# A change to a kernel

A Trainium2 kernel in raw Bass. Each change is traced through the code before it is run; then its result is given, and at the end why.

## The inputs

From the reference program:

~~~python
D_MODEL = 1024
BATCH = 1
SEQ = 1024
DEPTH = 1
DEC_BATCH = 8
DEC_SEQ = 16
PAST_LEN = 256
CHUNK = 64
D_RNN = D_MODEL
RNN_HEADS = 16
RNN_HEAD_DIM = D_RNN // RNN_HEADS
CONV_WIDTH = 4
RG_C = 8.0
D_SGU = D_MODEL
SGU_HEADS = 8
SGU_HEAD_DIM = D_SGU // SGU_HEADS
SGU_CHUNK = 128
D_FF = 2816
D_IN = 2 * D_RNN + 2 * D_SGU + 2 * D_MODEL
N_MOD = 9
EPS = 1e-6
kernel_name = 'hybrid_rglru_sgu_stream_step'
_drawn_inputs = setup_inputs
def setup_inputs(seed: int = 0) -> dict:
    key = jax.random.key(seed)
    ks = iter(jax.random.split(key, 48))
    def nrm(shape, scale):
        return jax.random.normal(next(ks), shape, jnp.float32) * scale
    L, D = DEPTH, D_MODEL
    inp = {}
    inp['x_prompt'] = nrm((BATCH, SEQ, D), 1.0)
    inp['x_sample'] = nrm((DEC_BATCH, DEC_SEQ, D), 1.0)
    inp['cache_conv'] = nrm((L, DEC_BATCH, CONV_WIDTH - 1, D_RNN), 1.0)
    inp['state_rglru'] = nrm((L, DEC_BATCH, D_RNN), 0.5)
    inp['c_prompt'] = nrm((BATCH, D), 1.0)
    inp['c_sample'] = nrm((DEC_BATCH, D), 1.0)
    inp['w_ada_final'] = nrm((D, 2 * D), 0.5 * D ** -0.5)
    inp['b_ada_final'] = nrm((2 * D,), 0.01)
    inp['g_final'] = 1.0 + nrm((D,), 0.02)
    inp['w_ada'] = nrm((L, D, N_MOD * D), 0.5 * D ** -0.5)
    inp['b_ada'] = nrm((L, N_MOD * D), 0.01)
    inp['g_ffn1'] = 1.0 + nrm((L, D), 0.02)
    inp['w_ffn1_gate'] = nrm((L, D, D_FF), D ** -0.5)
    inp['w_ffn1_up'] = nrm((L, D, D_FF), D ** -0.5)
    inp['w_ffn1_down'] = nrm((L, D_FF, D), D_FF ** -0.5)
    inp['g_mix'] = 1.0 + nrm((L, D), 0.02)
    inp['w_in'] = nrm((L, D, D_IN), D ** -0.5)
    inp['w_conv'] = nrm((L, CONV_WIDTH, D_RNN), CONV_WIDTH ** -0.5)
    inp['b_conv'] = nrm((L, D_RNN), 0.01)
    inp['w_rg_a'] = nrm((L, RNN_HEADS, RNN_HEAD_DIM, RNN_HEAD_DIM), RNN_HEAD_DIM ** -0.5)
    inp['b_rg_a'] = nrm((L, D_RNN), 0.01)
    inp['w_rg_x'] = nrm((L, RNN_HEADS, RNN_HEAD_DIM, RNN_HEAD_DIM), RNN_HEAD_DIM ** -0.5)
    inp['b_rg_x'] = nrm((L, D_RNN), 0.01)
    a_c = jax.random.uniform(next(ks), (L, D_RNN), jnp.float32, minval=0.9, maxval=0.999)
    s = a_c ** (1.0 / RG_C)
    inp['rg_lambda'] = jnp.log(s) - jnp.log1p(-s)
    inp['ln_v_g'] = 1.0 + nrm((L, D_SGU), 0.02)
    inp['ln_v_b'] = nrm((L, D_SGU), 0.01)
    inp['w_spatial'] = nrm((L, SGU_HEADS, SGU_CHUNK, SGU_CHUNK), SGU_CHUNK ** -0.5)
    inp['b_spatial'] = 1.0 + nrm((L, SGU_HEADS, SGU_CHUNK), 0.02)
    inp['w_out'] = nrm((L, D, D), D ** -0.5)
    inp['g_ffn2'] = 1.0 + nrm((L, D), 0.02)
    inp['w_ffn2_gate'] = nrm((L, D, D_FF), D ** -0.5)
    inp['w_ffn2_up'] = nrm((L, D, D_FF), D ** -0.5)
    inp['w_ffn2_down'] = nrm((L, D_FF, D), D_FF ** -0.5)
    return inp
def setup_inputs(seed=0):
    import zlib
    import numpy as np
    out = dict(_drawn_inputs(seed))
    spreads = {}
    factors = {'b_ada_final': 4.344,
     'g_final': 27.879,
     'g_ffn1': 8.0,
     'b_rg_a': 31.585,
     'b_rg_x': 8.0,
     'ln_v_g': 23.375,
     'ln_v_b': 45.931,
     'b_spatial': 198.806,
     'g_ffn2': 23.647}
    for name, (base, spread) in spreads.items():
        noise = np.random.default_rng([zlib.crc32(name.encode()), seed]).standard_normal(out[name].shape)
        drawn = base * np.exp(spread * noise) if base else spread * noise
        out[name] = __import__('jax').numpy.asarray(drawn.astype(out[name].dtype))
    for name, factor in factors.items():
        out[name] = (out[name] * factor).astype(out[name].dtype)
    return out
~~~

## The kernel

This version passes the check below. Parts that the changes do not touch are left out, as marked.

~~~python
import itertools
import numpy as np
import concourse.bass as bass
from concourse import mybir
F32 = mybir.dt.float32
F32R = mybir.dt.float32r
ALU = mybir.AluOpType
ACT = mybir.ActivationFunctionType
ds = bass.ds
P = 128
D = 1024
KT = D // P
KH = KT // 2
SEQ = 1024
NS, LS = 8, 16
NSEQ = 1 + NS
TOK = SEQ + NS * LS
# ... lines 18 to 20 left out
PH = SEQ // 2
NT = TOK // P
# ... lines 23 to 38 left out
GROUP = 32
SIDES = P // GROUP
# ... lines 41 to 45 left out
SHIFT1, SCALE1, GATE1, SHIFTM, SCALEM, GATEM, SHIFT2, SCALE2, GATE2, SHIFTF, SCALEF = range(11)
# ... lines 47 to 50 left out
A11, A21 = (0, 2), (1, 3)
S1, S2, A12, A22, S3, S4 = (4, 5), (6, 7), (8, 9), (10, 11), (12, 13), (14, 15)
O_B11, O_T1, O_T2, O_B21, O_T3, O_T4, O_B22 = range(7)
# ... lines 54 to 90 left out
FACTORS_MADE = {name: n for n, name in enumerate(
# ... lines 92 to 118 left out
def build(nc, ins, outs):
    cursor = [1152]
    def at(name, shape, dtype=F32, offset=None):
        size = 4 * int(np.prod(shape[1:]))
        if offset is None:
            offset = cursor[0]
            cursor[0] += -(-size // 32) * 32
        assert offset + size <= nc.sbuf_usable_end, name
        return nc.alloc_sbuf_tensor_at(name, shape, dtype, offset=offset, align_bytes=32)
    ident = at("ident", [P, P])
    ones = at("ones", [P, 8])
    ada = at("ada", [P, NADA, NSEQ])
    vecT = at("vecT", [P, NVEC])
    badaT = at("badaT", [P, NADA])
# ... lines 133 to 138 stand in the diff
    vstd = at("vstd", [P, NT + 1])
    bnst = at("bnst", [P, NT, 2, 6])
    fold = at("fold", [P, NSEQ])
# ... lines 142 to 144 left out
    base = cursor[0]
    SLOT = 4 * 2 * KH * PH
    ring_at = base + 7 * SLOT + 8192
    raw_at = ring_at + 32768
    s1_at = raw_at + 16384
    keep_at = s1_at + 4096
    spare_at = keep_at + 4096
# ... lines 152 to 157 stand in the diff
    wraw = at("wraw", [P, 2, 2, KH, 2 * P], offset=raw_at)
    s1 = at("s1", [P, 2, KH, P], offset=s1_at)
    x = at("x", [P, KT, TOK], offset=x_at)
    def over_x(name, k, half, dtype=F32):
        return at(name, [P, PH], dtype, offset=x_at + 4 * (TOK * k + half * PH))
    g11 = at("g11", [P, PH], offset=keep_at)
    h11 = at("h11", [P, PH], offset=keep_at + 2048)
# ... lines 165 to 169 left out
    ada_in = [over_x(f"ada_in{i}", *place) for i, place in enumerate(((3, 0), (7, 0), (6, 1), (7, 1)))]
# ... lines 171 to 199 left out
    acc = [n_acc[i % 2] for i in range(4)]
# ... lines 201 to 215 left out
    w_ada_sb = at("w_ada_sb", [P, 2 * FIRST, KT, HALF], offset=base)
    xrow = at("xrow", [P, NT, D], offset=base + 4 * SLOT)
    small_at = base + 4 * SLOT + 4 * NT * D
    vrow = at("vrow", [NVEC, P], offset=small_at)
    brow = at("brow", [NADA, P], offset=small_at + 512)
# ... lines 221 to 227 stand in the diff
    w_lo = at("w_lo", [P, RING, UNIT], F32R, offset=ring_at + 24576)
    raw = at("raw", [P, 2, UNIT], offset=ring_at + 49152)
    v_all = at("v_all", [P, NT, D], offset=base)
    row = 4 * TOK
    gg, ug, ww, ii, qn, rt, v_in = (at(name, [P, TOK], offset=base + row * i) for i, name in
                                    enumerate(("gg", "ug", "ww", "ii", "qn", "rt", "v_in")))
    sig = at("sig", [P, NCH, CH], offset=base + 7 * row)
    b_at = base + 7 * SLOT - 4096
# ... lines 236 to 241 left out
    xr = at("xr", [P, HIST + SEQ + NS * (HIST + LS) + 1], offset=spare_at + 16384)
# ... lines 243 to 258 left out
    rg_dram = nc.dram_tensor("rg_dram", [KT, P, 2 * P], F32).ap()
    h_dram = nc.dram_tensor("h_dram", [ROUNDS * 7 * P, 2, PH], F32).ap()
    hs_dram = nc.dram_tensor("hs_dram", [ROUNDS * P, 2, 2, P], F32).ap()
    def sem(name):
        return nc.alloc_semaphore(name)
# ... lines 264 to 272 left out
    x_spilled = sem("x_spilled")
    x_spilled_late = sem("x_spilled_late")
# ... lines 275 to 281 stand in the diff
    vn_stored = [sem(f"vn_stored{b}") for b in range(3)]
    v_loaded = sem("v_loaded")
# ... lines 284 to 288 left out
    x_turned = sem("x_turned")
    ada_mm = sem("ada_mm")
    ada_folded = sem("ada_folded")
    sumsq_mm = sem("sumsq_mm")
# ... lines 293 to 330 left out
    samples_act = sem("samples_act")
    w_lo_ready = sem("w_lo_ready")
    u_lo_ready = sem("u_lo_ready")
    u_sum = sem("u_sum")
    op_scaled = sem("op_scaled")
    op_sum = sem("op_sum")
# ... lines 337 to 350 left out
    mod_step = sem("mod_step")
    x_in = sem("x_in")
# ... lines 353 to 377 left out
    yrow_dve = sem("yrow_dve")
    tail_ready = sem("tail_ready")
# ... lines 380 to 386 stand in the diff
    ws_masked = sem("ws_masked")
    def samples(ap):
# ... lines 389 to 391 left out
    def per_sample(v, k):
        return ada[:, v * KT + k, 1:NSEQ].unsqueeze(2).broadcast_to([P, NS, LS])
    def per_sample_of(v, k, count):
        return ada[:, v * KT + k:v * KT + k + count, 1:NSEQ].unsqueeze(3).broadcast_to([P, count, NS, LS])
    def scaled_blocks(f, half, c):
        return NSQ * f + 4 * SCALED[f].index((half, c))
    def prompt_scalar(v, k):
        return ada[:, v * KT + k, 0:1]
# ... lines 400 to 404 left out
    def split_lo(dve, n, par, slot_):
        dve.wait_ge(w_hi_ready, n + 1)
        nc.vector.tensor_tensor(w_lo[:, slot_, :], raw[:, par, :], w_hi[:, slot_, :].bitcast(F32),
                                ALU.subtract).then_inc(w_lo_ready, 1)
# ... lines 409 to 430 left out
    def summed(f, g, i):
        return g * 8 + (f * ALL * 8 + i)
# ... lines 433 to 436 left out
    def no_round_before(f, g):
        return f == 0 and isinstance(g, int) and g == 0
# ... lines 439 to 459 left out
                return {"A11": raw_tile(m, 0, 0, n), "A21": raw_tile(m, 0, 1, n), "S1": s1[:, m, 0:n, :],
                        "S2": raw_tile(m, 0, 0, n), "A12": raw_tile(m, 1, 0, n), "A22": raw_tile(m, 1, 1, n),
                        "S3": raw_tile(m, 0, 1, n), "S4": raw_tile(m, 1, 0, n)}[name]
    def unit_hi(act, f, g, u):
# ... lines 464 to 469 left out
        else:
            which = {S1: (1, 2), S3: (3, 5), S2: (4, 6), S4: (7, 8)}
            act.wait_ge(u_sum, summed(f, g, next(c[m] for pair, c in which.items() if u in pair)))
# ... lines 473 to 479 left out
    def unit_lo(dve, f, g, u):
        n = depth(g)
# ... lines 482 to 488 stand in the diff
            m = i - 1
            dve.wait_ge(wraw_loaded[2 * m], loaded)
            dve.wait_ge(wraw_loaded[2 * m + 1], loaded)
            out, a, b, op = s1[:, m, 0:n, :], raw_tile(m, 0, 1, n), raw_tile(m, 1, 1, n), ALU.add
        elif i in (3, 5):
            m = (i - 3) // 2
            dve.wait_ge(u_lo_ready, made(f, g, A21[m]))
            dve.wait_ge(u_sum, summed(f, g, 1 + m))
            out, a, b, op = raw_tile(m, 0, 1, n), raw_tile(m, 0, 0, n), raw_tile(m, 0, 1, n), ALU.subtract
        elif i in (4, 6):
            m = (i - 4) // 2
            dve.wait_ge(u_lo_ready, made(f, g, A11[m]))
            dve.wait_ge(u_sum, summed(f, g, i - 1))
            out, a, b, op = raw_tile(m, 0, 0, n), s1[:, m, 0:n, :], raw_tile(m, 0, 0, n), ALU.subtract
# ... lines 503 to 511 stand in the diff
        kk = k if o in (O_B11, O_T1, O_T2, O_T3) else k + KH
        c = 1 if o in (O_T3, O_B22) else 0
        return x[:, kk, c * PH:(c + 1) * PH]
    def tile_rows(sp, t):
        rows = ins["x_prompt"].rearrange("b (n s) d -> s (b n) d", s=P)
        prompt = min(3 * t + 3, NT - 1)
        sp.dma_start(xrow[:, 3 * t:prompt, :], rows[:, 3 * t:prompt, :]).then_inc(x_loaded[t], 16)
        if prompt < 3 * t + 3:
            sp.dma_start(xrow[:, NT - 1, :], ins["x_sample"].rearrange("b s d -> (b s) d")).then_inc(x_loaded[t], 16)
    def xr_samples(t):
        return t[:, HIST + SEQ:HIST + SEQ + NS * (HIST + LS)].rearrange("p (b l) -> p b l", b=NS)
    block = nc.Block()
    with block:
        @block.sync
        def _(sp):
# ... lines 527 to 533 left out
            sp.dma_start(crow[0:1, :], ins["c_prompt"]).then_inc(c_loaded, 16)
            sp.dma_start(crow[1:NSEQ, :], ins["c_sample"]).then_inc(c_loaded, 16)
# ... lines 536 to 576 left out
                sp.dma_start(slot[name][:, 0:n, :, :].bitcast(F32), src).then_inc(slot_loaded[name], 16)
            def load_samples(group):
                q0, n = GROUPS[group]
# ... lines 580 to 585 stand in the diff
                    next_weights(f, g, 1, 0)
                    next_weights(f, g, 0, 1)
                    next_weights(f, g, 1, 1)
# ... lines 589 to 592 left out
                def stores_after(f_, g):
                    for i in range(3, 7):
                        store_stage(f_, g, i)
# ... lines 596 to 601 stand in the diff
                next_weights(f, g, 0, 1)
                next_weights(f, g, 1, 1)
                def after(event, rho=-1):
# ... lines 605 to 698 left out
            def spill(rows, stored, cols=slice(0, TOK)):
                sp.dma_start(x_dram[:, rows, cols], x[:, rows, cols]).then_inc(stored, 16)
# ... lines 701 to 705 left out
            sp.wait_ge(x_in, 8)
            spill(slice(0, KH), x_spilled, slice(0, PH))
            tile_rows(sp, 2)
            ada_half(2)
# ... lines 710 to 727 stand in the diff
                sp.dma_start(x_dram[:, rows, cols], x2[:, rows, cols]).then_inc(stored, 16)
            w_in = ins["w_in"].rearrange("o k n -> (o k) n")
            w_v = w_in.rearrange("(k p) n -> p k n", p=P)
            sp.wait_ge(x_written, XW_ROUND * (DOWN - 1))
            spill2(slice(0, KH), slice(0, SEQ), x_spilled)
            sp.wait_ge(u_sum, summed(0, ALL - 1, 6))
            for q in range(8):
# ... lines 735 to 739 left out
                if q == 3:
                    sp.wait_ge(x_written, XW_FFN1)
                    spill2(slice(KH, KT), slice(0, SEQ), x_spilled_late)
                    sp.wait_ge(xs_written, 2)
                    sp.dma_start(x_dram[:, :, SEQ:TOK], x2[:, :, SEQ:TOK]).then_inc(merged_stored, 16)
                if q == 5:
                    sp.wait_ge(xn_lo_ready, 2 * KT + 1)
                    sp.dma_start(lng[:, :], ins["ln_v_g"].broadcast_to([P, D])).then_inc(ws_loaded, 16)
                    sp.dma_start(lnb[:, :], ins["ln_v_b"].broadcast_to([P, D])).then_inc(ws_loaded, 16)
# ... lines 749 to 758 left out
            def mix_units(j):
# ... lines 760 to 766 left out
                unit_in(n + 3, 1, rg_dram.rearrange("k p n -> (k p) n")[ds(j * P, P), :], raw[:, 1, 0:2 * P])
# ... lines 768 to 770 left out
                sp.wait_ge(merged_ready, j + 1)
                sp.dma_start(merged_dram.rearrange("k p n -> (k p) n")[ds(j * P, P), :],
                             merged[:, :]).then_inc(merged_stored, 16)
# ... lines 774 to 780 stand in the diff
                sp.dma_start(vn_dram.rearrange("t p n -> p t n")[:, 3 * b:3 * b + 3, :], v_all[:, 3 * b:3 * b + 3, :])\
                  .then_inc(vn_stored[b], 16)
# ... lines 783 to 831 left out
            sp.dma_start(x_dram[:, 6:8, 0:PH], x[:, 6:8, 0:PH]).then_inc(x_spilled_late, 16)
            sp.wait_ge(x_written, XW_OUT)
            sp.wait_ge(x_spilled_late, 64)
            sp.dma_start(x_dram[:, 6:8, PH:TOK], x[:, 6:8, PH:TOK]).then_inc(x_spilled_late, 16)
# ... lines 836 to 859 left out
        def _(pool):
# ... lines 861 to 865 left out
            nc.gpsimd.affine_select(out=ident[:, :], in_=ident[:, :], compare_op=ALU.not_equal, fill=1.0,
                                    base=0, pattern=[[-1, P]], channel_multiplier=1).then_inc(const_ready, 1)
            def load_parts(f):
                pool.wait_ge(op_lo_ready, 28 * f + 28)
                for h in HALVES[f]:
                    if h < WADA_HALVES:
                        w, col = ins["w_ada"].rearrange("o k n -> (o k) n"), FIRST * D + h * HALF
                    else:
                        w, col = ins["w_ada_final"], (h - WADA_HALVES) * HALF
                    for r in range(PARTS):
                        n = h * PARTS + r
                        if n > PARTS * HALVES[f][0]:
                            pool.wait_ge(ada_mm, 2 * FIRST + n)
                        for s in range(SIDES):
# ... lines 880 to 888 stand in the diff
            pool.wait_ge(ws_loaded, 16 * (4 + NS))
            for w in (ws_raw, wd_raw):
                nc.gpsimd.affine_select(out=w[:, :, :], in_=w[:, :, :], compare_op=ALU.is_ge, fill=0.0,
                                        base=0, pattern=[[0, KT], [-1, P]], channel_multiplier=1)\
                  .then_inc(ws_masked, 1)
            with pool.Fori(0, KT) as j:
                pool.wait_ge(act_evicted, j * 21 + (2 * NT + 15))
                nc.gpsimd.tensor_tensor(ii[:, :], ii[:, :], xc[:, :], ALU.mult).then_inc(inputs_gated, 1)
                for c in range(NCH):
                    cols = slice(c * CH, (c + 1) * CH)
                    pool.wait_ge(act_evicted, j * 21 + (2 * NT + 16 + c))
                    nc.gpsimd.tensor_tensor(gg[:, cols], gg[:, cols], sig[:, c, :], ALU.mult).then_inc(branch_gated, 1)
            load_parts(1)
        @block.scalar
        def _(act):
# ... lines 904 to 929 left out
            def squares(i, lo, hi):
                src = x if i % 2 == 0 else x2
                for pos in range(lo, hi):
# ... lines 933 to 944 left out
                    nc.scalar.activation(dst, src[:, k, c * PH:(c + 1) * PH], ACT.Square).then_inc(squared, 1)
            def squares_of_samples(i):
# ... lines 947 to 951 left out
                nc.scalar.activation(sqs[i][:, :, :], src[:, :, SEQ:TOK], ACT.Square).then_inc(squared_s, 1)
            def scaled(c, k):
                wait_residual(3, c, k)
                blk_ = x2[:, k, c * PH:(c + 1) * PH]
                nc.scalar.activation(blk_, blk_, ACT.Identity, scale=prompt_scalar(SCALEF, k)).then_inc(y_scaled, 1)
            def root(i, c):
                act.wait_ge(sumsq_mm, summed_squares(i, c))
# ... lines 959 to 961 left out
            def row_squares(lo, hi):
                for t in range(lo, hi):
                    act.wait_ge(x_loaded[t // 3], 32 if t >= 6 else 16)
                    if t > 1:
                        act.wait_ge(sumsq_mm, t - 1)
                    nc.scalar.activation(spent[:, t % 2, :], xrow[:, t, :], ACT.Square, accum_out=nrst[:, t:t + 1])\
                      .then_inc(sumsq_mm, 1)
            def normalised(c, k):
                act.wait_ge(t_ready, c * KT + k + 1)
                nc.scalar.activation(xn_hi[:, k, c * PH:(c + 1) * PH], tbuf[:, k % 2, :], ACT.Identity,
                                     bias=prompt_scalar(SHIFTM, k)).then_inc(xn_hi_ready, 1)
# ... lines 973 to 975 left out
            def op_hi(f, o, tiles=slice(0, KH)):
                i = 2 * f
                v_shift = norm_scales(i)[0]
                if f == 0 and o in (O_B11, O_B21):
                    act.wait_ge(ada_ready, 2 if o == O_B11 else 4)
                elif f == 0 and o == O_T1:
                    act.wait_ge(ada_mm, 2)
                elif f == 0 and o == O_T3:
                    act.wait_ge(ada_mm, 5)
                elif f == 0 and o == O_T4:
                    act.wait_ge(ada_mm, 6)
                for k in range(tiles.start, tiles.stop):
                    dst = ops[:, o, 0, k, :]
                    if o in (O_B11, O_B21, O_B22):
                        act.wait_ge(op_scaled, scaled_blocks(f, *{O_B11: (0, 0), O_B21: (1, 0), O_B22: (1, 1)}[o]) + k + 1)
                        nc.scalar.activation(dst, op_block(o, k), ACT.Identity,
                                             bias=prompt_scalar(v_shift, k if o == O_B11 else k + KH))\
                          .then_inc(op_hi_ready, 1)
                    else:
                        act.wait_ge(op_sum, NSQ * f + {O_T1: 0, O_T2: 4, O_T3: 8, O_T4: 12}[o] + k + 1)
                        nc.scalar.activation(dst, op_block(o if o != O_T2 else O_T1, k), ACT.Copy)\
                          .then_inc(op_hi_ready, 1)
            def samples_hi(f, half=None):
                if f == 1:
                    act.wait_ge(xs_step, sample_steps(2) + 3)
                    nc.scalar.activation(xs_parts[:, 0, :, :], x[:, :, SEQ:TOK], ACT.Copy).then_inc(samples_act, 1)
                    return
                tiles = slice(half * KH, half * KH + KH)
                act.wait_ge(xs_step, 3 * half + 3)
                nc.scalar.activation(xs_parts[:, 0, tiles, :], xs_made[:, tiles, :], ACT.Copy).then_inc(samples_act, 1)
            def ffn(f):
# ... lines 1007 to 1016 left out
                def rows_of_half(g):
                    for h in half_of(f, g):
                        act.wait_ge(ada_mm, 2 * FIRST + PARTS * (h + 1))
                        act.wait_ge(ada_folded, 2 * FIRST + h)
                        nc.scalar.activation(ada_row[:, :], bank[ADA_BANK][:, :], ACT.Copy).then_inc(ada_row_ready, 1)
                def begin(g):
                    if not no_round_before(f, g) and (not isinstance(g, int) or g > 0):
                        act.wait_ge(stage_lo_ready, of_round(f, g - 1, 7, 4))
                    snap_up(g, 0, E_P1[0], g11[:, :], bank[XB[0]][:, :])
# ... lines 1026 to 1088 left out
                    stage(g, 5, h_sum, 3, g12)
                def opening_round():
                    op_hi(f, O_B11)
# ... lines 1092 to 1115 stand in the diff
                    samples_hi(f, 1)
                    unit_hi(act, f, 0, 10)
                    unit_hi(act, f, 0, 11)
                    op_hi(f, O_T2)
                    first_rows(4)
                    op_hi(f, O_T3)
                    unit_hi(act, f, 0, 12)
                    unit_hi(act, f, 0, 13)
                    op_hi(f, O_B22)
# ... lines 1125 to 1127 left out
                    first_rows(5)
                    op_hi(f, O_T4)
# ... lines 1130 to 1283 left out
            def tail_of(f):
# ... lines 1285 to 1335 left out
                act.wait_ge(x_spilled, 16 * 3)
# ... lines 1337 to 1341 left out
                nc.scalar.activation(xn_hi[:, :, SEQ:TOK], n_sqs[1][:, :, :], ACT.Copy).then_inc(xn_hi_ready, 1)
                v_split(4, E_P5[1])
                v_split(5, E_P3[1])
            def factor_copy(i, c):
                act.wait_ge(rstd_spread, 3 * i + (RANK[i][c] if i < 3 else 1))
                if c == 2:
                    nc.scalar.activation((acc_s if i > 0 else xs_factor)[:, :], bank[STAT[i][2]][:, P:2 * P], ACT.Copy).then_inc(samples_act, 1)
                else:
                    nc.scalar.activation(acc[i][:, c, :], bank[STAT[i][c]][:, :], ACT.Copy).then_inc(samples_act, 1)
# ... lines 1351 to 1353 left out
            def first_rows(n):
                act.wait_ge(ada_mm, n + 1)
                if n > 0:
                    act.wait_ge(ada_folded, n)
                nc.scalar.activation(ada_row[:, :], bank[FIRST_BANKS[n]][:, :], ACT.Copy)\
                  .then_inc(ada_row_ready, 1)
# ... lines 1360 to 1371 left out
            act.wait_ge(x_spilled_late, 16 * 3)
# ... lines 1373 to 1500 left out
        def _(dve):
# ... lines 1502 to 1507 left out
            def x_turned_in(t):
                for s in range(3):
                    for b in range(2):
                        dve.wait_ge(x_turned, 6 * t + 2 * s + b + 1)
                        tile = 3 * t + s
                        nc.vector.tensor_copy(
                            x[:, 4 * b:4 * b + 4, tile * P:(tile + 1) * P],
                            bank[TURN_BANKS[t][2 * s + b]][:, :].rearrange("p (k n) -> p k n", k=4)).then_inc(x_in, 1)
# ... lines 1516 to 1553 left out
            def scale_gain(v, lo=0, hi=KT):
                a = ada[:, v * KT + lo:v * KT + hi, :]
                g = vecT[:, gains[v] + lo:gains[v] + hi]
                nc.vector.scalar_tensor_tensor(a, a, 1.0, g.unsqueeze(2).broadcast_to([P, hi - lo, NSEQ]),
                                               ALU.add, ALU.mult).then_inc(mod_step, 1)
            def shift_difference(f):
                v = norm_scales(2 * f)[0]
                a = ada[:, v * KT:(v + 1) * KT, 0:1].rearrange("p k o -> p (k o)")
                nc.vector.tensor_tensor(dshift[:, 4 * f:4 * f + 4], a[:, KH:KT], a[:, 0:KH], ALU.subtract)\
                  .then_inc(mod_step, 1)
            def first_half(n):
                v, half = FIRST_HALVES[n]
                dve.wait_ge(ada_folded, n + 1)
                blocks = slice(v * KT + 4 * half, v * KT + 4 * half + 4)
                nc.vector.tensor_tensor(
                    ada[:, blocks, :],
                    bank[FIRST_BANKS[n]][:, 0:4 * NSEQ].rearrange("p (k n) -> p k n", k=4),
                    badaT[:, blocks].unsqueeze(2).broadcast_to([P, 4, NSEQ]), ALU.add).then_inc(ada_ready, 1)
# ... lines 1572 to 1584 left out
            def first_units(f):
# ... lines 1586 to 1590 left out
                weight_sum(dve, f, 0, 4)
# ... lines 1592 to 1595 left out
                weight_sum(dve, f, 0, 5)
                weight_sum(dve, f, 0, 6)
                unit_lo(dve, f, 0, 6)
                unit_lo(dve, f, 0, 7)
            def op_scale(f, kk, c):
                i = 2 * f
                dve.wait_ge(samples_act, FACTORS_MADE[i, c])
                if f == 0:
                    dve.wait_ge(mod_step, 1 if kk < KH else 2)
                    dve.wait_ge(*((x_spilled, x_spilled_late)[c], 16 if kk < KH else 32))
# ... lines 1606 to 1618 stand in the diff
                    nc.vector.scalar_tensor_tensor(op_block(O_T1, k), op_block(O_B22, k), sh, op_block(O_T1, k),
# ... lines 1620 to 1625 stand in the diff
                else:
                    dve.wait_ge(op_sum, NSQ * f + 4 + k + 1)
                    nc.vector.scalar_tensor_tensor(op_block(O_T4, k), op_block(O_T4, k), sh, op_block(O_T1, k),
                                                   ALU.add, ALU.subtract).then_inc(op_sum, 1)
            def op_lo(f, o, tiles=slice(0, KH)):
                v = norm_scales(2 * f)[0]
                for k in range(tiles.start, tiles.stop):
                    dve.wait_ge(op_hi_ready, 28 * f + 4 * HIGH_OPS[f].index(o) + k + 1)
                    hi, lo = ops[:, o, 0, k, :].bitcast(F32), ops[:, o, 1, k, :]
                    if o in (O_B11, O_B21, O_B22):
                        nc.vector.scalar_tensor_tensor(lo, op_block(o, k), prompt_scalar(v, k if o == O_B11 else k + KH),
                                                       hi, ALU.add, ALU.subtract).then_inc(op_lo_ready, 1)
                    else:
                        nc.vector.tensor_tensor(lo, op_block(o if o != O_T2 else O_T1, k), hi, ALU.subtract)\
                          .then_inc(op_lo_ready, 1)
            def samples_modulated(i, src, tmp, dst, rest=True):
                dve.wait_ge(samples_act, FACTORS_MADE[i, 2])
                rs = acc_s[:, :]
                nc.vector.tensor_tensor(tmp, src, rs.unsqueeze(1).broadcast_to([P, KT, P]),
                                        ALU.mult).then_inc(xs_step, 1)
# ... lines 1646 to 1649 left out
            def samples_scaled(i, tmp):
                dve.wait_ge(xs_step, sample_steps(i) + 1)
                nc.vector.tensor_tensor(samples_of(tmp), samples_of(tmp), per_sample_of(norm_scales(i)[1], 0, KT),
                                        ALU.mult).then_inc(xs_step, 1)
# ... lines 1654 to 1657 left out
            def first_samples(half):
                tiles = slice(half * KH, half * KH + KH)
                dve.wait_ge(samples_act, FACTORS_MADE[0, 2])
# ... lines 1661 to 1663 left out
                dve.wait_ge(mod_step, half + 1)
                dve.wait_ge(xs_step, 3 * half + 1)
                nc.vector.tensor_tensor(samples_of(xs_made[:, tiles, :]), samples_of(xs_made[:, tiles, :]),
                                        per_sample_of(SCALE1, half * KH, KH), ALU.mult).then_inc(xs_step, 1)
# ... lines 1668 to 1673 left out
            def first_samples_lo(half):
                tiles = slice(half * KH, half * KH + KH)
                dve.wait_ge(samples_act, FACTORS_MADE["hi", 0, half])
                nc.vector.tensor_tensor(xs_parts[:, 1, tiles, :], xs_made[:, tiles, :],
                                        xs_parts[:, 0, tiles, :].bitcast(F32), ALU.subtract).then_inc(xs_lo_ready, 1)
            def sample_operand(f):
                xs = x[:, :, SEQ:TOK]
                dve.wait_ge(samples_act, FACTORS_MADE["hi", f])
# ... lines 1682 to 1685 left out
            def ffn(f):
# ... lines 1687 to 1691 left out
                def stage(g, i, src):
                    dve.wait_ge(stage_hi_ready, of_round(f, g, 7, i + 1))
                    nc.vector.tensor_tensor(stage_lo[i % 3][:, :], src[:, :], stage_hi[i % 3][:, :].bitcast(F32),
                                            ALU.subtract).then_inc(stage_lo_ready, 1)
# ... lines 1696 to 1714 left out
                def sample_products(g):
                    dve.wait_ge(ffn_mm, done(f, g, E_K1[1]))
                    dve.wait_ge(sgate_act, of_round(f, g, 1, 1))
                    nc.vector.scalar_tensor_tensor(
                        hs_row, bank[SAMPLE_BANK][:, 2 * P:4 * P].rearrange("p (a l) -> p a l", a=2), 0.5, sgate,
                        ALU.mult, ALU.mult).then_inc(hs_ready, 1)
                def sample_low(g):
                    dve.wait_ge(hs_hi_ready, of_round(f, g, 1, 1))
                    nc.vector.tensor_tensor(hs_part(1),
                                            bank[SAMPLE_BANK][:, 0:2 * P].rearrange("p (a l) -> p a l", a=2),
                                            hs_part(0).bitcast(F32), ALU.subtract).then_inc(hs_lo_ready, 1)
                def quarter_sums(g):
                    dve.wait_ge(h_ready, of_round(f, g, 4, 4))
                    nc.vector.tensor_tensor(g11[:, :], h12[:, :], h11[:, :], ALU.subtract).then_inc(h_sum, 1)
                    nc.vector.tensor_tensor(g22[:, :], h22[:, :], h12[:, :], ALU.subtract).then_inc(h_sum, 1)
                    dve.wait_ge(h_sum, of_round(f, g, 4, 1))
                    nc.vector.tensor_tensor(g12[:, :], h22[:, :], g11[:, :], ALU.subtract).then_inc(h_sum, 1)
                    dve.wait_ge(h_sum, of_round(f, g, 4, 3))
                    nc.vector.tensor_tensor(g21[:, :], h21[:, :], g12[:, :], ALU.subtract).then_inc(h_sum, 1)
# ... lines 1734 to 1770 left out
                def second(g):
# ... lines 1772 to 1789 left out
                    weight_sum(dve, f, g + 1, 6)
# ... lines 1791 to 1801 left out
                def opening_round():
                    x_turned_in(2)
                    reciprocal(0, 1)
# ... lines 1805 to 1833 stand in the diff
                    first_samples_shifted(1)
                    for k in range(KH):
                        op_scale(f, k + KH, 1)
# ... lines 1837 to 1839 left out
                    for k in range(KH):
                        op_sum_(f, O_T2, k)
                    op_lo(f, O_T2)
                    weight_sum(dve, f, 0, 7)
                    weight_sum(dve, f, 0, 8)
                    for k in range(KH):
                        op_sum_(f, O_T3, k)
                    first_half(4)
                    op_lo(f, O_T3)
# ... lines 1849 to 1901 left out
                def sample_update(rr):
                    dve.wait_ge(srow_turned, 2 * f + rr + 1)
                    tmp = samples_of(stmp[rr][:, :, :])
                    nc.vector.tensor_tensor(
                        tmp, bank[SAMPLE_BANK + rr][:, :].rearrange("p (k b l) -> p k b l", k=4, b=NS),
                        per_sample_of(v_gate, 4 * rr, 4), ALU.mult).then_inc(gated_tmp, 1)
# ... lines 1908 to 1910 left out
                def down(rho):
# ... lines 1912 to 1955 left out
                    def last_of_first():
# ... lines 1957 to 2007 left out
                        nc.vector.tensor_tensor(xn_lo[:, :, SEQ:TOK], n_sqs[1][:, :, :],
                                                xn_hi[:, :, SEQ:TOK].bitcast(F32), ALU.subtract).then_inc(xn_lo_ready, 1)
# ... lines 2010 to 2240 left out
            def mix(j, ends=False):
# ... lines 2242 to 2329 left out
                for c in range(NCH):
                    cols = slice(c * CH, (c + 1) * CH)
                    dve.wait_ge(act_evicted, j * 21 + (2 * NT + 19 + c))
                    nc.vector.tensor_tensor(ug[:, cols], ug[:, cols], sig[:, c, :], ALU.mult).then_inc(gate_applied, 1)
# ... lines 2334 to 2337 left out
                nc.vector.tensor_tensor(gg[:, :], gg[:, :], qn[:, :], ALU.mult).then_inc(merge_step, 1)
# ... lines 2339 to 2356 left out
            for p in range(KT // 2 - 1):
# ... lines 2358 to 2364 left out
                if p == 0:
                    for o in range(2):
                        dve.wait_ge(w_hi_ready, U_OUT + 6 + o + 1)
                        nc.vector.tensor_tensor(w_last[:, 1, o, :], raw[:, o, :], w_last[:, 0, o, :].bitcast(F32),
                                                ALU.subtract).then_inc(w_lo_ready, 1)
# ... lines 2370 to 2377 left out
            dve.wait_ge(x_spilled, 96)
# ... lines 2379 to 2383 left out
            dve.wait_ge(x_spilled_late, 64)
# ... lines 2385 to 2390 left out
            dve.wait_ge(x_spilled_late, 80)
# ... lines 2392 to 2396 left out
        def _(pe):
# ... lines 2398 to 2403 left out
            def x_turn(t):
                pe.wait_ge(x_loaded[t], 16 * (1 + t // 2))
                for s in range(3):
                    for b in range(2):
                        if t == 1:
                            pe.wait_ge(x_in, 2 * s + b + 1)
                        elif t == 2:
                            pe.wait_ge(x_in, 12 if s < 2 else 12 + b + 1)
# ... lines 2412 to 2415 left out
                        last.then_inc(x_turned, 1)
# ... lines 2417 to 2424 left out
            def side(out, k, w):
                rows = slice(k % SIDES * GROUP, k % SIDES * GROUP + GROUP)
                return nc.tensor.matmul(out[rows, :], cT[:, k, :], w, start=k < SIDES, stop=k >= KT - SIDES,
                                        skip_group_check=True)
            def first_half(n, between=None):
                pe.wait_ge(ada_loaded[n], 16)
                if n == 1:
                    pe.wait_ge(rows_copied, 2)
                elif n in (2, 4, 5):
                    pe.wait_ge(ada_ready, (1, 3, 5)[(2, 4, 5).index(n)])
                for k in range(KT):
                    last = side(bank[FIRST_BANKS[n]], k, w_ada_sb[:, n, k, :])
                    if k == 1 and between is not None:
                        between()
                last.then_inc(ada_mm, 1)
# ... lines 2440 to 2445 left out
            def row_sums(i, c, srcs, opens, ends):
# ... lines 2447 to 2453 left out
                if ends:
                    last.then_inc(sumsq_mm, 1)
            def half_sums(i, c, first=0, last=NSQ):
                if i != 2:
                    pe.wait_ge(xs_written, i + c)
                elif c == 1:
                    pe.wait_ge(samples_act, FACTORS_MADE[2, 0])
# ... lines 2461 to 2471 left out
            def spread(i, c):
                pe.wait_ge(rstd_ready, 3 * i + RANK[i][c])
                for b in range(4 if c < 2 else 1):
                    col = NORM_COLS[c].start + b
                    place = b * P if c < 2 else P
                    last = nc.tensor.transpose(bank[STAT[i][c]][:, place:place + P],
                                               nrst[:, col:col + 1].broadcast_to([P, P]), ident[:, :])
                last.then_inc(rstd_spread, 1)
# ... lines 2480 to 2483 left out
            def first_factors():
                pe.wait_ge(x_in, 12)
# ... lines 2486 to 2493 left out
            def ffn(f):
                def units_ready(g, u):
                    pe.wait_ge(u_lo_ready, made(f, g, u))
                def prompt(g, u, o, out, first, last_, staged=False, between=None):
                    units_ready(g, u)
                    for k in range(KH):
                        if staged:
                            place = MADE_OPS[f].index(o)
                            pe.wait_ge(op_lo_ready, 28 * f + 4 * place + k + 1)
                        last = product(pe, out[:, :], u_hi[:, u % WRING, k * P:(k + 1) * P],
                                       u_lo[:, u % WRING, k * P:(k + 1) * P], ops[:, o, 0, k, :], ops[:, o, 1, k, :],
                                       first and k == 0, last_ and k == KH - 1)
                        if between is not None and k == 1:
                            between()
                    last.then_inc(ffn_mm, 1)
# ... lines 2509 to 2527 left out
                def part(h, r):
# ... lines 2529 to 2531 left out
                    last.then_inc(ada_mm, 1)
# ... lines 2533 to 2543 left out
                def hidden_turn(g):
                    pe.wait_ge(hs_ready, of_round(f, g, 1, 1))
                    for a in range(2):
                        last = nc.tensor.transpose(bank[SAMPLE_BANK][:, a * P:(a + 1) * P], hs_row[:, a, :],
                                                   ident[:, :])
# ... lines 2549 to 2561 stand in the diff
                    first_turn(3)
                    prompt(0, S1[0], O_T1, Z[0], True, False, True)
                    prompt(0, S1[1], O_T1, Z[1], True, False)
# ... lines 2565 to 2568 left out
                    first_half(4)
# ... lines 2570 to 2573 left out
                    first_half(5)
                    pe.wait_ge(snapped, snaps(f, 0, 3))
                    prompt(0, S3[0], O_T3, X[0], False, False, True, lambda: first_turn(5))
# ... lines 2577 to 2950 left out
            for k in range(KT):
                if k > 0:
                    pe.wait_ge(m_lo_ready, merged_count(k))
                rows = slice(k * P, (k + 1) * P)
# ... lines 2955 to 2966 left out
            for p in range(1, KT // 2):
                pe.wait_ge(w_lo_ready, U_OUT + 2 * p + 2)
                for c in range(NCH):
                    cols = slice(c * CH, (c + 1) * CH)
                    for o in range(2):
                        slot_ = wslot(U_OUT + 2 * p + o)
                        pe.wait_ge(x_written, XW_FFN1 + 6 * (p - 1) + 2 * c + o + 1)
                        for k in range(KT):
                            rows = slice(k * P, (k + 1) * P)
# ... lines 2976 to 3027 left out
def kernel(**inputs):
# ... lines 3029 to 3031 left out
    arrays, ins, outs = {}, {}, {}
    for name, a in inputs.items():
        arrays[f"in_{name}"] = np.ascontiguousarray(a)
        ins[name] = nc.dram_tensor(f"in_{name}", a.shape, F32, kind="ExternalInput").ap()
    for name, shape in _OUTS:
        outs[name] = nc.dram_tensor(f"out_{name}", shape, F32, kind="ExternalOutput").ap()
# ... lines 3038 to 3040 left out
~~~

## The check

Each version is built for the chip and then run in the instruction-level simulator with its race detector on. The run must end, and the outputs must be finite and agree with the reference within bounds. A version can fail by a data race, a semaphore race, a deadlock, NaN or inf, wrong values, a read of memory that it has not written, or a refusal by the build. The simulator fills memory that was never written with NaN and refuses most reads of bytes that still belong to an earlier tile.

## Change 1, to the kernel above

~~~diff
--- before.py
+++ after.py
@@ -133,6 +133,7 @@
     cT = at("cT", [P, KT, GROUP])
     histT = at("histT", [P, KT, 32])
     blk = at("blk", [P, 3])
+    zeros = at("zeros", [P, P // 2])
     epst = at("epst", [P, 8])
     tails = at("tails", [P, KT, TAIL])
     mv = at("mv", [P, NT, 2])
@@ -152,6 +153,7 @@
     x_at = (nc.sbuf_usable_end - 4 * KT * TOK) // 32 * 32
     assert spare_at + 2048 <= x_at
     ops = at("ops", [P, 7, 2, KH, PH], F32R, offset=base)
+    beside = at("beside", [P, KH, PH], offset=base + SLOT + SLOT // 2)
     xs_parts = at("xs_parts", [P, 2, KT, P], F32R, offset=base + 7 * SLOT)
     u_hi = at("u_hi", [P, WRING, KH * P], F32R, offset=ring_at)
     u_lo = at("u_lo", [P, WRING, KH * P], F32R, offset=ring_at + 16384)
@@ -221,7 +223,6 @@
     crow = at("crow", [NSEQ, D], offset=small_at + 1024)
     spw = at("spw", [P, 6, KT], offset=small_at + 5120)
     hrow = at("hrow", [32, D], offset=keep_at)
-    rg_sb = at("rg_sb", [P, KT, 2, P], offset=base + 5 * SLOT)
     xn_hi = at("xn_hi", [P, KT, TOK], F32R, offset=a_at)
     xn_lo = at("xn_lo", [P, KT, TOK], F32R, offset=a_at + 4 * KT * TOK)
     w_hi = at("w_hi", [P, RING, UNIT], F32R, offset=ring_at)
@@ -275,7 +276,6 @@
     c_loaded = sem("c_loaded")
     x_loaded = [sem(f"x_loaded{i}") for i in range(3)]
     rows_loaded = sem("rows_loaded")
-    rg_loaded = sem("rg_loaded")
     rg_stored = sem("rg_stored")
     ws_loaded = sem("ws_loaded")
     merged_stored = sem("merged_stored")
@@ -380,7 +380,8 @@
     const_ready = sem("const_ready")
     acc_added = sem("acc_added")
     const_step = sem("const_step")
-    rg_zeroed = sem("rg_zeroed")
+    zeros_ready = sem("zeros_ready")
+    kept_scaled = sem("kept_scaled")
     wd_zeroed = sem("wd_zeroed")
     inputs_gated = sem("inputs_gated")
     branch_gated = sem("branch_gated")
@@ -482,7 +483,7 @@
         dve.wait_ge(u_hi_ready, made(f, g, u))
         nc.vector.tensor_tensor(unit(u_lo, f, g, u, n), unit_source(u, n), unit(u_hi, f, g, u, n).bitcast(F32),
                                 ALU.subtract).then_inc(u_lo_ready, 1)
-    def weight_sum(dve, f, g, i):
+    def weight_sum(dve, f, g, i, engine=nc.vector):
         n = depth(g)
         loaded = g * 16 + (f * ALL + 1) * 16
         if i in (1, 2):
@@ -503,9 +504,9 @@
         else:
             m = i - 7
             dve.wait_ge(u_lo_ready, made(f, g, A12[m]))
-            dve.wait_ge(u_sum, summed(f, g, 4 + 2 * m))
+            dve.wait_ge(u_sum, summed(f, g, 6 if no_round_before(f, g) else 4 + 2 * m))
             out, a, b, op = raw_tile(m, 1, 0, n), raw_tile(m, 1, 0, n), raw_tile(m, 0, 0, n), ALU.subtract
-        nc.vector.tensor_tensor(out, a, b, op).then_inc(u_sum, 1)
+        engine.tensor_tensor(out, a, b, op).then_inc(u_sum, 1)
     def norm_scales(i):
         return ((SHIFT1, SCALE1), (SHIFTM, SCALEM), (SHIFT2, SCALE2), (SHIFTF, SCALEF))[i]
     def op_block(o, k):
@@ -580,6 +581,16 @@
                 src = hs_dram.rearrange("(q p) m a t -> p q m a t", p=P)[:, q0:q0 + n]
                 which = (0, 1, 2, 1)[group]
                 sp.dma_start(hs_in[group][:, 0:n].bitcast(F32), src).then_inc(hs_loaded[which], 16)
+            def gate_blocks(gate):
+                if gate == 0:
+                    sp.wait_ge(zeros_ready, 1)
+                blocks = rg_dram.rearrange("k p (g n) -> p k g n", g=2)
+                heads = ins[("w_rg_a", "w_rg_x")[gate]].rearrange("o (k h) i j -> h i (o k) j", h=2)
+                for h in range(2):
+                    rows, diag, off = (slice(64 * b, 64 * b + 64) for b in (h, h, 1 - h))
+                    sp.dma_start(blocks[rows, :, gate, diag], heads[h]).then_inc(rg_stored, 16)
+                    sp.dma_start(blocks[rows, :, gate, off], zeros[rows, :].unsqueeze(1).broadcast_to([64, KT, 64]))\
+                      .then_inc(rg_stored, 16)
             def ffn(f):
                 def round_(g):
                     next_weights(f, g, 0, 0)
@@ -596,6 +607,8 @@
                 for g in range(ROUNDS - 1):
                     round_(g)
                     stores_after(f, g)
+                    if f == 0 and g in (2, 3):
+                        gate_blocks(g - 2)
                 g = ROUNDS - 1
                 next_weights(f, g, 0, 0)
                 next_weights(f, g, 1, 0)
@@ -710,18 +723,14 @@
             weights(0, 0, 0, 1)
             weights(0, 0, 1, 1)
             ada_half(3)
+            sp.wait_ge(x_spilled, 16)
+            spill(slice(KH, KT), x_spilled, slice(0, PH))
             sp.wait_ge(x_in, 2 * NT)
             spill(slice(0, KH), x_spilled_late, slice(PH, TOK))
-            sp.wait_ge(x_spilled, 16)
-            spill(slice(KH, KT), x_spilled, slice(0, PH))
+            sp.wait_ge(x_spilled_late, 16)
+            spill(slice(KH, KT), x_spilled_late, slice(PH, TOK))
             sp.wait_ge(sumsq_mm, 9)
             ada_half(4)
-            sp.wait_ge(x_spilled_late, 16)
-            spill(slice(KH, KT), x_spilled_late, slice(PH, TOK))
-            sp.wait_ge(rg_loaded, 64)
-            sp.dma_start(rg_dram.rearrange("k p n -> p k n"),
-                         rg_sb[:, :, :, :].rearrange("p k g n -> p k (g n)")).then_inc(rg_stored, 16)
-            sp.wait_ge(rg_stored, 16)
             ada_half(5)
             ffn(0)
             def spill2(rows, cols, stored):
@@ -774,7 +783,7 @@
             n = U_MIX
             for q, sec in ((0, 0), (1, 1), (2, 2)):
                 unit_in(n + q, q % 2, columns(w_in, sec * D), wide(q % 2))
-            sp.wait_ge(rg_stored, 16)
+            sp.wait_ge(rg_stored, 16 * 8)
             unit_in(n + 3, 1, rg_dram[0], raw[:, 1, 0:2 * P])
             def store_vn(b):
                 sp.wait_ge(vn_ready, 3 * b + 3)
@@ -880,9 +889,17 @@
                             k = r * SIDES + s
                             pool.dma_start(ada_in[s][:, :], w[k * P:(k + 1) * P, col:col + HALF])\
                                 .then_inc(part_loaded, 16)
-            pool.wait_ge(x_turned, 12)
-            pool.wait_ge(sumsq_mm, 6)
-            nc.gpsimd.memset(rg_sb[:, :, :, :], 0.0).then_inc(rg_zeroed, 1)
+            nc.gpsimd.memset(zeros[:, :], 0.0).then_inc(zeros_ready, 1)
+            for i in range(3, 7):
+                weight_sum(pool, 0, 0, i, nc.gpsimd)
+            pool.wait_ge(samples_act, FACTORS_MADE[0, 1])
+            pool.wait_ge(mod_step, 1)
+            pool.wait_ge(op_scaled, scaled_blocks(0, 0, 1) + KH)
+            pool.wait_ge(x_spilled_late, 16)
+            for k in range(KH):
+                blk_ = x[:, k, PH:SEQ]
+                nc.gpsimd.scalar_tensor_tensor(blk_, blk_, prompt_scalar(SCALE1, k), acc[0][:, 1, :],
+                                               ALU.mult, ALU.mult).then_inc(kept_scaled, 1)
             load_parts(0)
             pool.wait_ge(xn_lo_ready, 2 * KT + 1)
             nc.gpsimd.memset(wd_raw[:, :, :], 0.0).then_inc(wd_zeroed, 1)
@@ -1092,24 +1109,18 @@
                     row_squares(6, NT)
                     root(0, 1)
                     root(0, 2)
-                    begin(0)
+                    factor_copy(0, 1)
+                    factor_copy(0, 2)
                     unit_hi(act, f, 0, 4)
                     unit_hi(act, f, 0, 5)
+                    first_rows(2)
+                    begin(0)
+                    op_hi(f, O_T1)
+                    samples_hi(f, 0)
                     begin_up(0)
-                    factor_copy(0, 1)
-                    factor_copy(0, 2)
-                    act.wait_ge(rg_zeroed, 1)
-                    for gate, name in enumerate(("w_rg_a", "w_rg_x")):
-                        for h in range(2):
-                            src = ins[name].rearrange("o (k h) i j -> h i (o k) j", h=2)[h]
-                            act.dma_start(rg_sb[64 * h:64 * h + 64, :, gate, 64 * h:64 * h + 64], src)\
-                               .then_inc(rg_loaded, 16)
-                    op_hi(f, O_T1)
-                    first_rows(2)
-                    samples_hi(f, 0)
+                    first_rows(3)
                     unit_hi(act, f, 0, 6)
                     unit_hi(act, f, 0, 7)
-                    first_rows(3)
                     unit_hi(act, f, 0, 8)
                     unit_hi(act, f, 0, 9)
                     op_hi(f, O_B21)
@@ -1606,13 +1617,19 @@
                 blk_ = x[:, kk, c * PH:(c + 1) * PH]
                 nc.vector.scalar_tensor_tensor(blk_, blk_, prompt_scalar(norm_scales(i)[1], kk), acc[i][:, c, :],
                                                ALU.mult, ALU.mult).then_inc(op_scaled, 1)
+            def first_scaled_beside():
+                dve.wait_ge(samples_act, FACTORS_MADE[0, 1])
+                dve.wait_ge(ada_mm, 2)
+                for k in range(KH):
+                    nc.vector.scalar_tensor_tensor(beside[:, k, :], x[:, k, PH:SEQ], prompt_scalar(SCALE1, k),
+                                                   acc[0][:, 1, :], ALU.mult, ALU.mult).then_inc(op_scaled, 1)
             def op_sum_(f, o, k):
                 v = norm_scales(2 * f)[0]
                 sh = prompt_scalar(v, k + KH)
                 if o == O_T1:
                     dve.wait_ge(op_scaled, scaled_blocks(f, 0, 1) + k + 1)
-                    nc.vector.tensor_tensor(op_block(O_B11, k), op_block(O_T3, k), op_block(O_B11, k),
-                                            ALU.subtract).then_inc(op_sum, 1)
+                    nc.vector.tensor_tensor(op_block(O_B11, k), beside[:, k, :] if f == 0 else op_block(O_T3, k),
+                                            op_block(O_B11, k), ALU.subtract).then_inc(op_sum, 1)
                 elif o == O_T2:
                     dve.wait_ge(op_scaled, scaled_blocks(f, 1, 1) + k + 1)
                     dve.wait_ge(op_sum, NSQ * f + k + 1)
@@ -1620,6 +1637,8 @@
                                                    ALU.add, ALU.subtract).then_inc(op_sum, 1)
                 elif o == O_T3:
                     dve.wait_ge(mod_step, 3 if f == 0 else 6)
+                    if f == 0:
+                        dve.wait_ge(kept_scaled, k + 1)
                     nc.vector.scalar_tensor_tensor(op_block(O_T3, k), op_block(O_B22, k),
                                                    dshift[:, 4 * f + k:4 * f + k + 1], op_block(O_T3, k),
                                                    ALU.add, ALU.subtract).then_inc(op_sum, 1)
@@ -1805,29 +1824,26 @@
                     reciprocal(0, 2)
                     weight_sum(dve, f, 0, 1)
                     weight_sum(dve, f, 0, 2)
+                    first_scaled_beside()
+                    for k in range(KH):
+                        op_sum_(f, O_T1, k)
                     unit_lo(dve, f, 0, 4)
                     unit_lo(dve, f, 0, 5)
-                    for k in range(KH):
-                        op_scale(f, k, 1)
-                    for k in range(KH):
-                        op_sum_(f, O_T1, k)
                     first_samples(0)
                     first_samples_shifted(0)
                     op_lo(f, O_T1)
                     first_samples_lo(0)
-                    for i in range(3, 7):
-                        weight_sum(dve, f, 0, i)
                     first_half(2)
                     dve.wait_ge(ada_ready, 3)
                     scale_gain(SCALE1, KH, KT)
-                    unit_lo(dve, f, 0, 6)
-                    unit_lo(dve, f, 0, 7)
                     for k in range(KH):
                         op_scale(f, k + KH, 0)
                     first_samples(1)
                     first_half(3)
                     dve.wait_ge(ada_ready, 4)
                     shift_difference(0)
+                    unit_lo(dve, f, 0, 6)
+                    unit_lo(dve, f, 0, 7)
                     unit_lo(dve, f, 0, 8)
                     unit_lo(dve, f, 0, 9)
                     op_lo(f, O_B21)
@@ -2549,13 +2565,14 @@
                     last.then_inc(hs_turned, 1)
                 def opening_round():
                     X, Z, W = ([bank[b] for b in pair] for pair in (XB, ZB, WB))
-                    prompt(0, A11[0], O_B11, X[0], True, False, True)
+                    def other_factors():
+                        pe.wait_ge(x_in, 2 * NT)
+                        spread(0, 1)
+                        spread(0, 2)
                     x_turn(2)
+                    prompt(0, A11[0], O_B11, X[0], True, False, True, other_factors)
+                    first_half(2)
                     prompt(0, A11[1], O_B11, X[1], True, False)
-                    pe.wait_ge(x_in, 2 * NT)
-                    spread(0, 1)
-                    spread(0, 2)
-                    first_half(2)
                     first_half(3, lambda: first_turn(2))
                     pe.wait_ge(xs_lo_ready, 1)
                     samples_in(0, 0)
~~~

### Trace

1. Hunks in order.
 - `zeros` [128,64] (256 B) joins the running cursor, so `base` grows by 256.
 - `beside` [128,4,512] is placed at `base + SLOT + SLOT // 2`.
 - `rg_sb`, `rg_loaded` and `rg_zeroed` go; `zeros_ready` and `kept_scaled` come.
 - `weight_sum` takes an engine, and for f=0, g=0 sums 7 and 8 wait for `u_sum` 6.
 - `gate_blocks` makes eight DMAs into `rg_dram`, and the later wait becomes 16*8.
 - SP reorders the spills and drops the rg store.
 - Pool memsets `zeros`, makes sums 3 to 6, and scales x[:,0:4,512:1024] in place.
 - ACT reorders its opening.
 - DVE gains `first_scaled_beside`, `op_sum_` reads `beside`, and the DVE opening is reordered.
 - PE runs `x_turn(2)` first and issues the spreads inside the first product.

2. Space. `SLOT` is 4*2*4*512 = 16384. The chain from `base` to `spare_at` is 114688+8192+32768+16384+4096+4096 = 180224. Several cursor tensors are left out, so the total against `x_at` cannot be formed. Growth is 256 B and `rg_sb` was never on the cursor. Nothing printed shows an overflow.

3. `beside` bytes. `ops` slot 1 starts at base+16384 and its low half at +8192, so `beside` is exactly `ops[:, O_T1, 1]`. Earlier owner: `w_ada_sb[:, 1]`, 8*512*4 = 16384 B, read by PE `first_half(1)`. `dve.wait_ge(ada_mm, 2)` covers that read. Next owner: `op_lo(O_T1)` writes low block k after `op_hi_ready`, and ACT's `op_hi` waits for `op_sum` k+1, which follows the read of `beside[:, k, :]`. Both edges are held by semaphores.

4. In-place scaling on Pool. It writes x[:,k,512:1024], k 0..3. Could it run under DVE's read into `beside`? `pool.wait_ge(op_scaled, scaled_blocks(0, 0, 1) + KH)` is the end of those four reads. Under the spill? SP's first late spill covers rows 0:4, columns 512:1152, and `x_spilled_late` 16 is its full count, because SP itself waits for 16 before issuing the second. The factor `acc[0][:, 1, :]` is guarded by `samples_act`, and the gain by `mod_step` 1. T3 then waits for `kept_scaled, k + 1`. All operands sit in SBUF, so GPSIMD's lack of a PSUM path does not matter. The Trainium skill does not say that GPSIMD lacks `scalar_tensor_tensor`.

5. SP spills and slots. The spill of rows 4:8, columns 0:512 needs `x_in` 8, waited earlier. The late spills follow `x_in` 18. `ada_half(5)` lands in slot 5, formerly `rg_sb`, where `xrow` also lies. `x_in` 18 implies that the PE turns of `xrow` are done, and `sumsq_mm` 9 implies that ACT's row squares are done. The removed rg waits guarded only `rg_sb`.

6. `rg_dram`. For each gate and h: rows 64h..64h+63, one diagonal 64-column block and one off-diagonal block, both over k 0..7. Two gates × two h × two DMAs = 8, so 128 increments, equal to `16 * 8`. Every quadrant is written. SP waits for `zeros_ready` before the first use of `zeros`. A count of 128 can be reached only by all eight in full.

7. PE and ACT order, for a cycle. PE: `x_turn(2)`, then the first A11 product, which at k=1 waits for `x_in` 18 and for the reciprocals. DVE's `x_turned_in(2)` and `reciprocal` need PE's turns and ACT's `root`; ACT reaches `root` without that product finishing. ACT `first_rows(2)` needs PE `first_half(2)`, issued after that product and without waiting for `begin(0)`. DVE `first_half(2)` needs `first_turn(2)`, whose row copy precedes `begin(0)`. DVE `first_half(3)` needs `first_turn(3)`, which precedes the S1 product. No cycle shows in the printed lines.

8. `u_sum`, which now has two producers. Before, DVE made all eight sums, so count n meant sum n. Now DVE makes 1, 2, 7, 8 and Pool makes 3, 4, 5, 6. Taking each Pool wait:
 - i=3 (m=0): `u_lo_ready` for A21[0] (unit 1), and `u_sum` 1. Only DVE's sum 1 can give the 1.
 - i=4: `u_sum` 3. Only 1, 2 and 3 can make 3.
 - i=5: `u_sum` 2, already passed by then.
 - i=6: `u_sum` 5, in order.
 - DVE 7 and 8: `u_sum` 6, which needs all of 3 to 6.
 Those hold.

9. The ACT waits on the same semaphore. `which = {S1: (1, 2), ...}` gives unit 4 `u_sum` ≥ 1 and unit 5 `u_sum` ≥ 2. Can 2 arrive without sum 2? Sum 1 takes the count to 1. Pool's i=3 needs only that 1 and the low part of unit 1. Sum 2 is later on DVE and has its own waits, `wraw_loaded[2]` and `wraw_loaded[3]`; the last weight load on SP is `weights(0, 0, 1, 1)`. Nothing puts Pool's i=3 after DVE's sum 2. So sums 1 and 3 can bring `u_sum` to 2 while s1[:, 1] is still being written.

10. Is the order restored elsewhere? `unit_lo(dve, f, 0, 4)` comes after sum 2 on DVE, but ACT's unit 5 does not wait for it. `factor_copy` precedes unit 4 on ACT and depends on reciprocals that DVE issues before sums 1 and 2. Were the low parts of units 0 to 3 made late, Pool 3 would be held back; the opening shows `unit_lo` only from unit 4, so they come earlier, in lines left out. The index map `made` is also left out; for unit 1 a later place than S1 would contradict the sequence 4, 5, 6 printed. The suspicion stands.

11. Of the other users, unit 6 waits for 4 and unit 7 for 6. Count 4 requires Pool's i=4, itself behind 3, hence behind sum 2. S3 waits for 3 and 5 later in ACT's program, after unit 7's 6. The only ambiguous count is 2.

12. Weighing. In likely timing DVE's sum 2 ends before the slower Pool sum 3, so values may come out right. Yet the wait for 2 can be met by either of two unordered increments, on DVE and on Pool, and a race detector looks at exactly that. The paired change of 4 + 2m to 6 repairs the DVE waits but not this ACT wait. The forecast is a semaphore race on `u_sum` at unit 5; an unordered read of `s1[:, 1]` would be its consequence.

Verdict before the run: it fails with a semaphore race (chance of passing: 25 in 100).

### Result

The version was refused by the build.

~~~text
ValueError: I-1425: Engine Pool is invalid for TensorScalarPtr instruction. Must be DVE. A scalar_tensor_tensor runs only on the Vector engine (DVE), and the compiler refuses the program. Use nc.vector.scalar_tensor_tensor
  line 3055, in kernel: build(nc, ins, outs)
  line 868, in build: @block.gpsimd
  line 901, in _: nc.gpsimd.scalar_tensor_tensor(blk_, blk_, prompt_scalar(SCALE1, k), acc[0][:, 1, :],
~~~

## Trying a fix

The refusal of instruction I-1425 stops the build: kernel line 901 issues `nc.gpsimd.scalar_tensor_tensor`, which becomes a TensorScalarPtr that Pool may not carry and the message reserves for DVE. Change 1 set this off by moving the in-place scaling of x[:, 0:4, 512:1024] from DVE to Pool. Step 4 checked only data order and memory. A repair that keeps the scaling on Pool needs the product (x times SCALE1) times factor in instructions Pool accepts. Two `tensor_tensor` multiplies keep the move and the rounding order; Pool already uses that form for `ii` and `gg`. The second must wait for the first, and DVE must wait for the second. No other printed Pool line uses the refused form. Behind it, steps 8 and 9 show Pool's sum 3 unordered against DVE's sum 2, so Pool must also wait for `u_sum` 2.

~~~diff
--- before.py
+++ after.py
@@ -891,4 +891,5 @@
                                 .then_inc(part_loaded, 16)
             nc.gpsimd.memset(zeros[:, :], 0.0).then_inc(zeros_ready, 1)
+            pool.wait_ge(u_sum, 2)
             for i in range(3, 7):
                 weight_sum(pool, 0, 0, i, nc.gpsimd)
@@ -899,6 +900,10 @@
             for k in range(KH):
                 blk_ = x[:, k, PH:SEQ]
-                nc.gpsimd.scalar_tensor_tensor(blk_, blk_, prompt_scalar(SCALE1, k), acc[0][:, 1, :],
-                                               ALU.mult, ALU.mult).then_inc(kept_scaled, 1)
+                nc.gpsimd.tensor_tensor(blk_, blk_, prompt_scalar(SCALE1, k).broadcast_to([P, PH]),
+                                        ALU.mult).then_inc(kept_scaled, 1)
+            pool.wait_ge(kept_scaled, KH)
+            for k in range(KH):
+                blk_ = x[:, k, PH:SEQ]
+                nc.gpsimd.tensor_tensor(blk_, blk_, acc[0][:, 1, :], ALU.mult).then_inc(kept_scaled, 1)
             load_parts(0)
             pool.wait_ge(xn_lo_ready, 2 * KT + 1)
@@ -1639,5 +1644,5 @@
                     dve.wait_ge(mod_step, 3 if f == 0 else 6)
                     if f == 0:
-                        dve.wait_ge(kept_scaled, k + 1)
+                        dve.wait_ge(kept_scaled, KH + k + 1)
                     nc.vector.scalar_tensor_tensor(op_block(O_T3, k), op_block(O_B22, k),
                                                    dshift[:, 4 * f + k:4 * f + k + 1], op_block(O_T3, k),
~~~

Pool now issues only `tensor_tensor` for the scaling. `kept_scaled` reaches 4 after the gains and 8 after the factors, and T3 waits for 5 to 8. The wait for `u_sum` 2 puts every Pool sum after both DVE sums, which need only weight loads, so no cycle arises. The remaining risk lies in the large reordering, whose left-out waits and buffer users could hide another race or deadlock that the refused build concealed. Chance of passing: 72 in 100.

The patched version passed the check.

The run confirms that the build accepts the split multiply; the patched version was not run on a chip. The patch cures the refusal, keeps the scaling on Pool, and gives up the overlap of Pool's sum 3 with DVE's sum 2. The `u_sum` wait was not tested alone, so its need is unproven; it also rests on left-out lines, among them those that make the low part of unit 1 and those at the start of Pool's program. "which need only weight loads" is false: on DVE, `x_turned_in(2)` and the reciprocals precede sums 1 and 2.

## Why change 1 failed

The engine an instruction is issued on must accept that instruction, whatever its operands and waits; the message of the build gives this rule. Before the change `op_scale` made the same product through `nc.vector.scalar_tensor_tensor`, as `first_scaled_beside` still does for its copy, and DVE is the engine the rule names.

On a chip. The build refuses this version, so no program exists and nothing reaches a chip.

The trace in hindsight. Step 4 went wrong. It took up the very instruction and passed it without having found anything that shows Pool accepts it. The printed code gave a warning: every `scalar_tensor_tensor` outside the new loop is on `nc.vector`, while compute on `nc.gpsimd` in the printed old code is `memset`, `affine_select` and `tensor_tensor`. This was the one Pool operation with no precedent there, and a build refusal comes before any race.

Steps 8 to 12 followed `u_sum`. The ambiguity at count 2 is there on the printed waits: Pool's i=3 needs `u_sum` 1 and the low part of A21[0], while unit 5 waits for 2. The patched version adds `pool.wait_ge(u_sum, 2)`, which removes it. Whether the checker would have reported it was not tested, since no run had the split multiply without that wait. The verdict was right that the version fails but named another fault than the one that stopped it.

To carry over. When a change moves an operation to another engine, check that this engine accepts that instruction before tracing its semaphores; `scalar_tensor_tensor` must stay on `nc.vector`, and an operation with no precedent on the new engine in the passing code is an open risk.
